# A change to a kernel

A Trainium2 kernel in Tile. Each change is traced through the code before it is run; then its result is given, and at the end why.

## The inputs

From the reference program:

~~~python
D_MODEL = 1024
BATCH = 1
SEQ = 1024
DEPTH = 1
GRID_W = 64
CTX_LEN = 256
EPS = 1e-6
N_MOD = 9
D_FF = 2816
HEAD_DIM = 64
N_Q_HEADS = 8
N_KV_HEADS = 2
GROUP = N_Q_HEADS // N_KV_HEADS
ATT_WIDTH = N_Q_HEADS * HEAD_DIM
KV_WIDTH = N_KV_HEADS * HEAD_DIM
Q_BLOCK = 128
ROPE_THETA = 10000.0
ROPE_PAIRS = HEAD_DIM // 4
ATT_SCALE = HEAD_DIM ** -0.5
HG_HEADS = 4
HG_DK = 128
HG_DV = 128
HG_WIDTH = HG_HEADS * HG_DK
HG_VWIDTH = HG_HEADS * HG_DV
HG_SCALE = HG_DK ** -0.5
CHUNK = 64
IN_SPLITS = (ATT_WIDTH, KV_WIDTH, KV_WIDTH, HG_WIDTH, HG_VWIDTH, HG_WIDTH, HG_WIDTH, HG_VWIDTH, D_MODEL, D_MODEL)
D_IN = sum(IN_SPLITS)
kernel_name = "hybrid_gqa_hgrn2_macaron_prefix_block"
_drawn_inputs = setup_inputs
def setup_inputs(seed: int = 0) -> dict:
    key = jax.random.key(seed)
    ks = jax.random.split(key, 20)
    nrm = lambda k, shape, s: jax.random.normal(k, shape, jnp.float32) * s
    gain = lambda k, shape: 1.0 + 0.02 * jax.random.normal(k, shape, jnp.float32)
    return {
        "x": nrm(ks[0], (BATCH, SEQ, D_MODEL), 1.0),
        "c": nrm(ks[1], (BATCH, D_MODEL), 1.0),
        "ctx": nrm(ks[2], (BATCH, CTX_LEN, D_MODEL), 1.0),
        "c_ctx": nrm(ks[3], (D_MODEL,), 1.0),
        "w_mod": nrm(ks[4], (DEPTH, D_MODEL, N_MOD * D_MODEL), 0.5 * D_MODEL ** -0.5),
        "b_mod": nrm(ks[5], (DEPTH, N_MOD * D_MODEL), 0.02),
        "norm_pre": gain(ks[6], (DEPTH, 3, D_MODEL)),
        "norm_post": gain(ks[7], (DEPTH, 3, D_MODEL)),
        "ffn_w_gate": nrm(ks[8], (DEPTH, 2, D_MODEL, D_FF), D_MODEL ** -0.5),
        "ffn_w_up": nrm(ks[9], (DEPTH, 2, D_MODEL, D_FF), D_MODEL ** -0.5),
        "ffn_w_down": nrm(ks[10], (DEPTH, 2, D_FF, D_MODEL), D_FF ** -0.5),
        "w_in": nrm(ks[11], (DEPTH, D_MODEL, D_IN), D_MODEL ** -0.5),
        "q_norm": gain(ks[12], (DEPTH, HEAD_DIM)),
        "k_norm": gain(ks[13], (DEPTH, HEAD_DIM)),
        "hg_lower_bound": nrm(ks[14], (2, DEPTH + 1, HG_WIDTH), 0.1),
        "hg_norm": gain(ks[15], (DEPTH, HG_DV)),
        "w_att_out": nrm(ks[16], (DEPTH, ATT_WIDTH, D_MODEL), ATT_WIDTH ** -0.5),
        "w_hg_out": nrm(ks[17], (DEPTH, HG_VWIDTH, D_MODEL), HG_VWIDTH ** -0.5),
        "w_o": nrm(ks[18], (DEPTH, D_MODEL, D_MODEL), D_MODEL ** -0.5),
    }
def setup_inputs(seed=0):
    import zlib
    import numpy as np
    out = dict(_drawn_inputs(seed))
    spreads = {}
    factors = {'ctx': 4.752,
     'norm_pre': 5.996,
     'norm_post': 7.37,
     'q_norm': 8.0,
     'k_norm': 8.0,
     'hg_lower_bound': 8.0,
     'hg_norm': 8.0}
    for name, (base, spread) in spreads.items():
        noise = np.random.default_rng([zlib.crc32(name.encode()), seed]).standard_normal(out[name].shape)
        drawn = base * np.exp(spread * noise) if base else spread * noise
        out[name] = __import__('jax').numpy.asarray(drawn.astype(out[name].dtype))
    for name, factor in factors.items():
        out[name] = (out[name] * factor).astype(out[name].dtype)
    return out
~~~

## The kernel

This version passes the check below. Parts that the changes do not touch are left out, as marked.

~~~python
from contextlib import ExitStack
import concourse.bass as bass
import concourse.tile as tile
from concourse import mybir
from concourse.masks import make_identity
from concourse._compat import with_exitstack
F32 = mybir.dt.float32
R = mybir.dt.float32r
U8 = mybir.dt.uint8
I32 = mybir.dt.int32
BF16 = mybir.dt.bfloat16
AF = mybir.ActivationFunctionType
ALU = mybir.AluOpType
AX = mybir.AxisListType
PSUM = bass.MemoryType.PSUM
DRAM = bass.MemoryType.DRAM
P = 128
D = 1024
KT = D // P
SEQ = 1024
NCTX = 256
T = SEQ + NCTX
DFF = 2816
NF = DFF // P
EPS = 1e-6
RSQRT_SEED = float(0x5F3759DF)
CHUNK = 64
NQH = 8
NKV = 2
HD = 64
NKT = T // P
KV_W = 128
HG_SCALE = 128 ** -0.5
ATT_SCALE = HD ** -0.5
HGH = 4
TOK_COLS = ((0, 256), (256, 512), (512, 768), (1280, 1536), (1536, 1792))
COL_COLS = ((768, 1280), (1792, 5376))
B_HQ, B_FF, B_FB, B_G, B_GA, B_GB = 0, 4, 8, 12, 16, 24
CH = ((0, 512), (512, 512), (1024, 256))
LAST = ((1, 256, 256),)
TAIL = 256
FULL = tuple((i, 0, n) for i, (_, n) in enumerate(CH))
def f32(ap):
    return ap.bitcast(F32)
@with_exitstack
def hybrid_block(ctx: ExitStack, tc: tile.TileContext, xT, cc, cols, w_mod, w_gate, w_up, w_down, w_tok, w_col,
                 w_mrg, w_o, q_norm, k_norm, cos_t, sin_t, mask_f, mask_b, out_t, out_e):
    nc = tc.nc
    act, dve, pool, pe, sp = nc.scalar, nc.vector, nc.gpsimd, nc.tensor, nc.sync
    const = ctx.enter_context(tc.tile_pool(name="const", bufs=1))
    up = ctx.enter_context(tc.tile_pool(name="u", bufs=1))
    stp = ctx.enter_context(tc.tile_pool(name="stage", bufs=3))
    dram = ctx.enter_context(tc.tile_pool(name="dram", bufs=1, space=DRAM))
    uc_ctx = ExitStack()
    ucp = uc_ctx.enter_context(tc.tile_pool(name="uc", bufs=1, side="right"))
    ident = const.tile([P, P], F32, name="ident")
    make_identity(nc, ident)
    ident_r = const.tile([P, P], R, name="ident_r")
    dve.tensor_copy(ident_r, ident)
    ones = const.tile([P, P], F32, name="ones")
    dve.memset(ones, 1.0)
    x1T = dram.tile([D, T], F32, name="x1T")
    x2T = dram.tile([D, SEQ], F32, name="x2T")
    q_d = dram.tile([SEQ, 512], F32, name="q_d")
    oatt_d = dram.tile([512, SEQ], F32, name="oatt_d")
    ohg_d = dram.tile([512, SEQ], F32, name="ohg_d")
    hq_d = dram.tile([512, SEQ], F32, name="hq_d")
    hg_d = dram.tile([512, SEQ], F32, name="hg_d")
    hv_d = dram.tile([T, 512], F32, name="hv_d")
    f_d = [dram.tile([512, T], F32, name=f"f{i}_d") for i in range(2)]
    gate_d = [dram.tile([D, SEQ], F32, name=f"gate{i}_d") for i in range(2)]
    uh = [(up if i < 2 else ucp).tile([P, KT, n], R, name=f"uh{i}") for i, (_, n) in enumerate(CH)]
    ul = [(up if i < 2 else ucp).tile([P, KT, n], R, name=f"ul{i}") for i, (_, n) in enumerate(CH)]
    def load_w(wp, src, a, eng=dve):
        st = stp.tile([P, 1024], F32, name="st")
        sp.dma_start(out=st, in_=src)
        hi = wp.tile([P, 1024], R, name="w")
        lo = wp.tile([P, 1024], R, name="w")
        act.copy(hi, st)
        eng.tensor_tensor(lo, st, f32(hi), op=ALU.subtract)
        return (hi.rearrange("p (a b) -> p a b", a=a), lo.rearrange("p (a b) -> p a b", a=a))
    def rows_p(ap):
        return ap.rearrange("(a p) b -> p a b", p=P)
    def term(ps, t, first, last):
        lh, ll, rh, rl = t
        pe.matmul(ps, lh, rh, start=first, stop=False)
        pe.matmul(ps, lh, rl, start=False, stop=False)
        pe.matmul(ps, ll, rh, start=False, stop=last)
    def mm3(ps, terms):
        for i, t in enumerate(terms):
            term(ps, t, i == 0, i == len(terms) - 1)
    def evac(k, dst, src):
        if k % 2:
            dve.tensor_copy(dst, src)
        else:
            act.copy(dst, src)
    col = const.tile([P, 137], F32, name="col")
    bias_c = col[:, 0:72].rearrange("p (m d) -> p m d", d=KT)
    npre = col[:, 72:96].rearrange("p (m d) -> p m d", d=KT)
    npost = col[:, 96:120].rearrange("p (m d) -> p m d", d=KT)
    lb = const.tile([P, 2, HGH], F32, name="lb")
    oml = const.tile([P, 2, HGH], F32, name="oml")
    le = const.tile([P, 2, 2, HGH], F32, name="le")
    mods = const.tile([P, 9, KT, 2], F32, name="mods")
    gpre = const.tile([P, 3, KT, 2], F32, name="gpre")
    gpost = const.tile([P, 3, KT, 2], F32, name="gpost")
    def lower_bounds(raw):
        sp.dma_start(out=raw, in_=cols[:, 121:137])
        lbr = raw.rearrange("p (a e h) -> p a e h", a=2, e=2)
        dve.tensor_tensor(lb, lbr[:, :, 0], lbr[:, :, 1], op=ALU.max)
        for e in range(2):
            dve.tensor_tensor(le[:, :, e], lbr[:, :, e], lb, op=ALU.subtract)
        act.activation(le, le, AF.Exp)
        dve.tensor_tensor(lb, le[:, :, 0], le[:, :, 1], op=ALU.add)
        dve.reciprocal(lb, lb)
        dve.tensor_tensor(lb, lb, le[:, :, 0], op=ALU.mult)
        dve.tensor_scalar(oml, lb, -1.0, 1.0, op0=ALU.mult, op1=ALU.add)
    def finish_mod(m, ds, ss):
        i, kind = divmod(m, 3)
        shape = [P, ds.stop - ds.start, ss.stop - ss.start]
        def wide(v):
            return v[:, ds].unsqueeze(2).broadcast_to(shape)
        md = mods[:, m, ds, ss]
        dve.tensor_tensor(md, md, wide(bias_c[:, m]), op=ALU.add)
        if kind == 1:
            dve.scalar_tensor_tensor(gpre[:, i, ds, ss], md, 1.0, wide(npre[:, i]), op0=ALU.add, op1=ALU.mult)
        elif kind == 2:
            dve.scalar_tensor_tensor(gpost[:, i, ds, ss], md, 1.0 if i == 1 else 0.5, wide(npost[:, i]),
                                     op0=ALU.mult, op1=ALU.mult)
    def dot(st, junk, row, out):
        dve.scalar_tensor_tensor(junk, st, 1.0, row, op0=ALU.mult, op1=ALU.mult, accum_out=out)
    def mod_first(d, s, st, split=False):
        for m in (1, 0):
            t = st()
            sp.dma_start(out=t, in_=w_mod[m * KT + d])
            to = mods[:, m, d, s:s + 1]
            if split and m == 0:
                pool.tensor_tensor(t, t, crow[s], op=ALU.mult)
                act.activation(t, t, AF.Copy, accum_out=to)
            else:
                dot(t, t, crow[s], to)
            finish_mod(m, slice(d, d + 1), slice(s, s + 1))
    def mod_stream(ms, junkp):
        halves = []
        def step(m, d):
            ss = range(2 if m < 5 else 1)
            st = stp.tile([P, D], F32, name="st")
            sp.dma_start(out=st, in_=w_mod[m * KT + d])
            if d == 0:
                halves[:] = [const.tile([P, 2, KT], F32, name="mh", bufs=2)]
# ... lines 151 to 155 left out
            if d == KT - 1:
                for s in ss:
                    dve.tensor_tensor(mods[:, m, :, s], mods[:, m, :, s], halves[0][:, s], op=ALU.add)
                finish_mod(m, slice(0, KT), slice(0, len(ss)))
        return [(lambda m=m, d=d: step(m, d)) for m in ms for d in range(KT)]
    def rsqrt(r, src, width):
        w = const.tile([P, 32], F32, name="nw", bufs=4)
        n = r.shape[-1]
        t, q = w[:, 0:n], w[:, 16:16 + n]
        dve.tensor_scalar(t, src, 1.0 / width, EPS, op0=ALU.mult, op1=ALU.add)
        ri = r.bitcast(I32)
        dve.tensor_scalar(ri, t.bitcast(I32), -0.5, RSQRT_SEED, op0=ALU.mult, op1=ALU.add)
        for _ in range(3):
            dve.scalar_tensor_tensor(q, r, -0.5, r, op0=ALU.mult, op1=ALU.mult)
            dve.tensor_tensor(q, q, t, op=ALU.mult)
            dve.scalar_tensor_tensor(r, q, 1.5, r, op0=ALU.add, op1=ALU.mult)
    class Norms:
        def __init__(self, tp, psp, nacc=2, nsq=2, nxt=3, ndg=2, dgw=256, dg='dg'):
            self.dg = dg
            self.tp, self.psp, self.bufs, self.dgw = tp, psp, dict(acc=nacc, sq=nsq, xt=nxt, dg=ndg), dgw
            self.todo = []
        def tile(self, name, n):
            return self.tp.tile([P, self.dgw if name == "dg" else 512], F32, name=name, bufs=self.bufs[name])[:, 0:n]
        def bank(self):
            return self.psp.tile([P, 512], F32, name="cb")
        def columns(self, accs, n, width):
            nt = n // P
            ps = self.bank()
            for g in range(nt):
                for j, acc in enumerate(accs):
                    pe.matmul(ps[:, g:g + 1], acc[:, g * P:(g + 1) * P], ones[:, 0:1], start=(j == 0),
                              stop=(j == len(accs) - 1))
            r = const.tile([P, 4], F32, name="rc", bufs=4)[:, 0:nt]
            rsqrt(r, ps[:, 0:nt], width)
            return r
        def diag(self, accs, n, width):
            r = self.columns(accs, n, width)
            dg = self.tile(self.dg, n)
            for g in range(n // P):
                dve.tensor_scalar(dg[:, g * P:(g + 1) * P], ident, r[:, g:g + 1], None, op0=ALU.mult)
            return dg
        def spread(self, dg, n):
            ps = self.bank()[:, 0:n]
            for g in range(n // P):
                pe.matmul(ps[:, g * P:(g + 1) * P], ones, dg[:, g * P:(g + 1) * P], start=True, stop=True)
            return ps
        def squares(self, y, c0, n, j, acc):
            yj = y[:, 2 * j:2 * j + 2, c0:c0 + n]
            sq = (acc if j == 0 else self.tile("sq", 2 * n)).rearrange("p (a b) -> p a b", a=2)
            act.activation(sq, yj, AF.Square)
            if j:
                a3 = acc.rearrange("p (a b) -> p a b", a=2)
                dve.tensor_tensor(a3, a3, sq, op=ALU.add)
        def chain(self, sub, y, post, src, dst, pre):
            i, c0, n = sub
# ... lines 211 to 213 left out
            def halves(acc):
                return [acc[:, 0:n], acc[:, n:2 * n]]
            acc = self.tile("acc", 2 * n)
# ... lines 217 to 222 left out
            acc = self.tile("acc", 2 * n) if pre is not None else None
            for j in range(nj):
                xt = self.tile("xt", 2 * n).rearrange("p (a b) -> p a b", a=2)
                sp.dma_start(out=xt, in_=rows_p(src[2 * j * P:(2 * j + 2) * P, o:o + n]))
                yj = y[:, 2 * j:2 * j + 2, c0:c0 + n]
                for e in range(2):
                    yd = yj[:, e]
                    dve.scalar_tensor_tensor(yd, yd, gpost[:, post, 2 * j + e, s:s + 1], r, op0=ALU.mult, op1=ALU.mult)
                pool.tensor_tensor(yj, yj, xt, op=ALU.add)
                if pre is not None:
                    self.squares(y, c0, n, j, acc)
            sp.dma_start(out=rows_p(dst[:, o:o + n]), in_=y[:, :, c0:c0 + n])
            if pre is not None:
# ... lines 236 to 240 left out
                for j in range(nj):
# ... lines 242 to 248 left out
                    pool.tensor_tensor(ul[i][:, 2 * j:2 * j + 2, c0:c0 + n], yj, f32(hj), op=ALU.subtract)
        def add(self, *args, **kw):
            g = self.chain(*args, **kw)
            self.todo.append([g, next(g), args[0][0]])
        def pump(self):
            for it in list(self.todo):
                it[1] -= 1
                if it[1] < 0:
                    try:
                        it[1] = next(it[0])
                    except StopIteration:
                        self.todo.remove(it)
        def drain(self, chunks=(0, 1, 2)):
            while any(it[2] in chunks for it in self.todo):
                self.pump()
    def ffn(which, chunks, heads, ends, ys, wp, hp, psA, psB, finish, start, pump, tasks=(), before=lambda sub: None):
# ... lines 265 to 267 left out
        def work():
            slots[1] += 1
            while slots[0] - len(tasks) < min(slots[0], slots[0] * slots[1] / slots[2]):
                tasks.pop(0)()
        def gu(ws, sub, k_outer=False, pump=None):
            i, c0, n = sub
            cs_ = slice(c0, c0 + n)
            acc = [[psA.tile([P, 512], F32, name="bank")[:, 0:n] for _ in range(2)] for _ in ws]
            if k_outer:
# ... lines 277 to 289 left out
            for pg, pu in acc:
                sl = hp.tile([P, 512], F32, name="sl", bufs=2)[:, 0:n]
                hh, hl = [hp.tile([P, 512], R, name="h")[:, 0:n] if i < 2 else hp.tile([P, 256], R, name="hc", bufs=4)
# ... lines 293 to 300 left out
        def down(ws, hs, sub, d, first, urgent=False):
            i, c0, n = sub
            py = psB.tile([P, 512], F32, name="y")[:, 0:n]
            mm3(py, [(w[0][:, d, :], w[1][:, d, :], h[0], h[1]) for w, h in zip(ws, hs)])
            yd = ys[i][:, d, c0:c0 + n]
            with tc.high_priority(None if urgent else 0):
                if first:
                    act.copy(yd, py)
                else:
                    dve.tensor_tensor(yd, py, yd, op=ALU.add)
        def gcol(wsrc, f):
            return load_w(wp, wsrc[which, f], KT)
        def row(f):
            return load_w(wp, w_down[which, f], KT)
        def block(b, todo):
            fs = (2 * b, 2 * b + 1)
            hs = {sub[0]: [] for sub in todo}
            for f in fs:
                w = (gcol(w_gate, f), gcol(w_up, f))
                for sub in todo:
                    hs[sub[0]] += gu([w], sub, pump=pump)
                    work()
            ws = [row(f) for f in fs]
            for d in range(0, KT, 2):
                for sub in todo:
# ... lines 326 to 330 left out
        def block_by_chunk(b, todo):
# ... lines 332 to 334 left out
            for j, sub in enumerate(todo):
# ... lines 336 to 339 left out
                hs = gu(gw, sub, k_outer=(b == 0), pump=pump)
                ws = ws or [row(f) for f in fs]
                if b == 0 and j + 1 < len(todo):
                    start(todo[j + 1][0])
# ... lines 344 to 362 left out
    w1 = w1_ctx.enter_context(tc.tile_pool(name="w1", bufs=10))
    np_ = n1_ctx.enter_context(tc.tile_pool(name="ffn1n", bufs=1, side="right"))
    psN = n1_ctx.enter_context(tc.tile_pool(name="ps1c", bufs=2, space=PSUM, side="right"))
    nrm = Norms(np_, psN, dg='sq')
    ys = [None] * 3
    for i, cm in ((1, n1_ctx), (0, y1_ctx), (2, y1_ctx)):
        yp = cm.enter_context(tc.tile_pool(name=f"ffn1y{i}", bufs=1, side="right"))
        ys[i] = yp.tile([P, KT, CH[i][1]], F32, name=f"y{i}")
    with f1_ctx:
        hp = f1_ctx.enter_context(tc.tile_pool(name="ffn1", bufs=8))
        psA = f1_ctx.enter_context(tc.tile_pool(name="ps1a", bufs=4, space=PSUM))
        psB = f1_ctx.enter_context(tc.tile_pool(name="ps1y", bufs=2, space=PSUM))
        def sl(n):
            return hp.tile([P, 512], F32, name="sl", bufs=2)[:, 0:n]
        crow = [hp.tile([P, D], F32, name=f"crow{s}", bufs=1) for s in range(2)]
        rows = {}
        def fetch(i):
            o, n = CH[i]
            for j in range(KT // 2):
                sp.dma_start(out=ys[i][:, 2 * j:2 * j + 2, :], in_=rows_p(xT[2 * j * P:(2 * j + 2) * P, o:o + n]))
        def row_norms(i):
            n = CH[i][1]
            acc = nrm.tile("acc", n)
            for d in range(KT):
                sq = acc if d == 0 else nrm.tile("sq", n)
                act.activation(sq, ys[i][:, d, :], AF.Square)
                if d:
                    dve.tensor_tensor(acc, acc, sq, op=ALU.add)
            ps = nrm.spread(nrm.diag([acc], n, D), n)
            rows[i] = nrm.tile("acc", n)
            act.copy(rows[i], ps)
        def build_u(i, before):
            o, n = CH[i]
            s = 1 if i == 2 else 0
            for d in range(KT):
                before(d)
                u32 = nrm.tile("xt", n) if i in (2,) else sl(n)
                h = uh[i][:, d, :]
                pool.tensor_tensor(u32, ys[i][:, d, :], rows[i], op=ALU.mult)
                act.activation(u32, u32, AF.Identity, bias=mods[:, 0, d, s:s + 1], scale=gpre[:, 0, d, s:s + 1])
                act.copy(h, u32)
                pool.tensor_tensor(ul[i][:, d, :], u32, f32(h), op=ALU.subtract)
        spare = ys[2].rearrange("p a b -> p (a b)").rearrange("p (t d) -> p t d", d=D)
        turn = [0]
        def stage():
            return stp.tile([P, D], F32, name="st")
        def next_spare():
            turn[0] += 1
            return spare[:, turn[0] % 2] if turn[0] % 3 else stage()
# ... lines 412 to 415 left out
                def before(d):
                    mod_first(d, 0, next_spare)
                    if d == 4:
                        fetch(1)
                    if d == 7:
                        row_norms(1)
# ... lines 422 to 426 left out
                def before(d):
                    if d == 4:
                        row_norms(2)
                    mod_first(d, 1, stage)
# ... lines 431 to 433 left out
        sp.dma_start(out=crow[0], in_=cc[0:1].partition_broadcast(P))
        sp.dma_start(out=col, in_=cols)
        act.activation(crow[0], crow[0], AF.Silu)
        fetch(0)
        def finish1(sub):
            nrm.add(sub, ys[sub[0]], 0, xT, x1T, 1)
        tasks = mod_stream((2, 3, 4, 5, 6, 7, 8), lambda: nrm.tile("sq", 512))
        ffn(0, FULL, ((1, FULL),),
# ... lines 442 to 445 left out
    def tok_cols(wp, j, eng=dve):
        return [load_w(wp, w_tok[j, e], 4, eng) for e in range(2)]
    def proj_tok(ps, ws, i, t):
        a = ws[0][0].shape[1]
        ts = slice(t * P, (t + 1) * P)
        mm3(ps, [(uh[i][:, k, ts], ul[i][:, k, ts], ws[k // a][0][:, k % a, :], ws[k // a][1][:, k % a, :])
                 for k in range(KT)])
    def proj_T(ps, w, i):
        mm3(ps, [(w[0][:, k, :], w[1][:, k, :], uh[i][:, k, :], ul[i][:, k, :]) for k in range(KT)])
    class Fillers:
        def __init__(self, wp, ep, psF, eng=dve, alt=True):
            self.alt = alt
            self.eng, self.loads, self.loaded = eng, [], 0
            self.wp, self.ep, self.psF, self.todo, self.done, self.total = wp, ep, psF, [], 0, 0
        def bank(self):
            return self.psF.tile([P, 512], F32, name="fb")
        def stage(self):
            return self.ep.tile([P, 512], F32, name="ft", bufs=2)
        def cols(self, blk, j, dst, chunks):
            box = []
            def load():
                box.append(load_w(self.wp, w_col[blk + j], KT, self.eng))
            def one(i):
                o, n = CH[i]
                ps = self.bank()[:, 0:n]
                proj_T(ps, box[0], i)
                t = self.stage()[:, 0:n]
                with tc.high_priority():
                    evac(i if self.alt else 0, t, ps)
                sp.dma_start(out=dst[j * P:(j + 1) * P, o:o + n], in_=t)
            self.add(load, [(lambda i=i: one(i)) for i in chunks])
        def hv(self, c0):
            box = []
            def load():
                box.append(tok_cols(self.wp, 3 + c0 // 256, self.eng))
            def one(i, t):
                ps = self.bank()[:, 0:256]
                proj_tok(ps, box[0], i, t)
                s = self.stage()[:, 0:256]
                with tc.high_priority():
                    evac(t, s, ps)
                o = CH[i][0] + t * P
                sp.dma_start(out=hv_d[o:o + P, c0:c0 + 256], in_=s)
            self.add(load, [(lambda i=i, t=t: one(i, t)) for i in range(3) for t in range(CH[i][1] // P)])
        def add(self, load, items):
            g = len(self.loads)
            self.loads.append(load)
            self.todo += [(g, it) for it in items]
        def prefetch(self, g):
            while self.loaded <= min(g, len(self.loads) - 1):
                self.loads[self.loaded]()
                self.loaded += 1
        def next(self):
            g, it = self.todo.pop(0)
            self.prefetch(g + 1)
            it()
        def upto(self, frac):
            self.total = max(self.total, len(self.todo) + self.done)
            while self.todo and self.done < self.total * frac:
                self.done += 1
                self.next()
    def head_rms(tp, v, nh, gain, cs, out):
        w = 2 * nh * HD
        sq = tp.tile([P, 512], F32, name="sq", bufs=2)[:, 0:w]
        sq4 = sq.rearrange("p (t h d) -> p t h d", t=2, d=HD)
        act.activation(sq4, v, AF.Square)
        ss = const.tile([P, 16], F32, name="ssh", bufs=4)[:, 0:2 * nh]
        dve.tensor_reduce(ss, sq.rearrange("p (h d) -> p h d", d=HD), axis=AX.X, op=ALU.add)
        rsqrt(ss, ss, HD)
        rb = ss.rearrange("p (t h) -> p t h", t=2).unsqueeze(3).broadcast_to([P, 2, nh, HD])
# ... lines 516 to 519 left out
        n = tp.tile([P, 512], F32, name="nn", bufs=2)[:, 0:w]
# ... lines 521 to 530 left out
        dve.tensor_tensor(out, n4, gc.unsqueeze(2).broadcast_to([P, 2, nh, HD]), op=ALU.mult)
        dve.tensor_tensor(out, out, sq4, op=ALU.add)
    with tc.tile_pool(name="mix", bufs=1, reuse_waits="tile") as mp, \
            tc.tile_pool(name="ps2a", bufs=2, space=PSUM, reuse_waits="tile") as psA, ExitStack() as att_ctx:
        qk_ctx = ExitStack()
        psQ = qk_ctx.enter_context(tc.tile_pool(name="psQ", bufs=4, space=PSUM, reuse_waits="tile"))
        qp = qk_ctx.enter_context(tc.tile_pool(name="qk", bufs=1, reuse_waits="tile"))
        def bank(dt=F32):
            return psA.tile([P, 512], dt, name="bank")
        rt = stp.tile([P, 1024], F32, name="st").rearrange("p (s t d) -> p s t d", s=2, t=8)
        gains = qp.tile([P, 2, HD], F32, name="gains")
        gcs = [qp.tile([P, 1024], F32, name=f"gcs{i}").rearrange("p (s t d) -> p s t d", s=2, t=8) for i in range(2)]
        kT = [mp.tile([P, T], R, name=f"kT{g}") for g in range(NKV)]
        vv = mp.tile([P, NKT, NKV, 2, HD], R, name="vv")
# ... lines 545 to 557 left out
        def rope(s, i, ti):
            return (gcs[s][:, 0, ti:ti + 2], gcs[s][:, 1, ti:ti + 2]) if i < 2 else None
        def pair(ws, i, t):
            ps = psQ.tile([P, 512], F32, name="qb")
            for e in range(2):
                proj_tok(ps[:, e * 256:(e + 1) * 256], ws, i, t + e)
            return ps.rearrange("p (t h d) -> p t h d", t=2, d=HD)
        def kv_pair(i, t):
            ti = CH[i][0] // P + t
            ps = pair(wkv, i, t)
            k32 = qp.tile([P, 2, NKV, HD], F32, name="k32", bufs=2)
            head_rms(qp, ps[:, :, 0:NKV], NKV, gains[:, 1], rope(1, i, ti), k32)
            khl = qp.tile([P, 2, NKV, 2, HD], R, name="khl", bufs=2)
# ... lines 571 to 573 left out
            for g in range(NKV):
                for e in range(2):
                    pe.transpose(pt[:, (2 * g + e) * P:(2 * g + e + 1) * P],
                                 khl[:, e, g].rearrange("p s d -> p (s d)"), ident_r)
            for g in range(NKV):
# ... lines 579 to 584 left out
        def q_pair(i, t, half):
            ti = CH[i][0] // P + t
            ps = pair(wq[half], i, t)
            q32 = qp.tile([P, 2, 256], F32, name="q32", bufs=2)
            head_rms(qp, ps, NQH // 2, gains[:, 0], rope(0, i, ti), q32.rearrange("p t (h d) -> p t h d", d=HD))
            sp.dma_start(out=rows_p(q_d[ti * P:(ti + 2) * P, half * 256:(half + 1) * 256]), in_=q32)
            for _ in range(2):
                nrm.pump()
# ... lines 593 to 600 left out
        psF = att_ctx.enter_context(tc.tile_pool(name="ps2f", bufs=2, space=PSUM, side="right", reuse_waits="tile"))
# ... lines 602 to 623 left out
        ap_ = att_ctx.enter_context(tc.tile_pool(name="att", bufs=1, reuse_waits="tile"))
        psO = att_ctx.enter_context(tc.tile_pool(name="ps2o", bufs=1, space=PSUM, reuse_waits="tile"))
        psS = att_ctx.enter_context(tc.tile_pool(name="psS", bufs=1, space=PSUM, reuse_waits="tile"))
        units = [(qb, h) for qb in range(4) for h in range(NQH)]
        qsrc = {}
        def load_q(n):
            qb, h = units[n]
            if h == 0:
                q32 = stp.tile([P, 1024], F32, name="st").rearrange("p (t d) -> p t d", t=2)
                sp.dma_start(out=q32, in_=q_d[qb * 256:(qb + 1) * 256, :].rearrange("(t p) d -> p t d", p=P))
                qsrc[qb] = q32
            qd = ap_.tile([P, 2, 2, 2, HD], R, name="qd", bufs=2)
# ... lines 636 to 639 left out
            for s in range(2):
                for t in range(2):
                    pe.transpose(pt[:, (s * 2 + t) * P:(s * 2 + t + 1) * P],
                                 qd[:, s, t].rearrange("p a d -> p (a d)"), ident_r)
            qT = ap_.tile([P, 512], R, name="qT", bufs=2)
            act.copy(qT, f32(pt))
            return qT
        def softmax(n, qT, t):
            g = units[n][1] // (NQH // NKV)
            S = psS.tile([P, 1536], F32, name="S")[:, 0:T]
            for c0 in range(0, T, 512):
                cs_ = slice(c0, min(c0 + 512, T))
                for s in range(2):
                    pe.matmul(S[:, cs_], qT[:, (s * 2 + t) * P:(s * 2 + t + 1) * P], kT[g][:, cs_],
                              start=(s == 0), stop=(s == 1))
            m = const.tile([P, 4], F32, name="mx", bufs=4)[:, 0:4]
            dve.reduce_max(m[:, 0:1], S, axis=AX.X)
            dve.tensor_scalar(m[:, 1:2], m[:, 0:1], -ATT_SCALE, None, op0=ALU.mult)
            pr = ap_.tile([P, T], F32, name="pr", bufs=4)
# ... lines 659 to 662 left out
        def prob_T(prob, kp):
            pt = bank()
            for a in range(2):
                kt = 2 * kp + a
                for t in range(2):
                    pe.transpose(pt[:, (a * 2 + t) * P:(a * 2 + t + 1) * P], prob[t][:, kt * P:(kt + 1) * P], ident)
            ph = ap_.tile([P, 2, 256], R, name="ph", bufs=3)
            pl = ap_.tile([P, 2, 256], R, name="pl", bufs=3)
            act.copy(ph.rearrange("p a q -> p (a q)"), pt)
            dve.tensor_tensor(pl.rearrange("p a q -> p (a q)"), pt, f32(ph).rearrange("p a q -> p (a q)"),
                              op=ALU.subtract)
            return ph, pl
        def att_v(n, po, kp, pp):
            g = units[n][1] // (NQH // NKV)
            for a in range(2):
                kt = 2 * kp + a
                v2 = vv[:, kt, g].rearrange("p s d -> p (s d)")
                pe.matmul(po, v2, pp[0][:, a], start=(kt == 0), stop=False)
                pe.matmul(po, v2, pp[1][:, a], start=False, stop=(kt == NKT - 1))
        qT = load_q(0)
        prob = [softmax(0, qT, t) for t in range(2)]
        for n, (qb, h) in enumerate(units):
# ... lines 685 to 689 left out
            po = psO.tile([P, 256], F32, name="po")
# ... lines 691 to 702 left out
            ob = ap_.tile([P, 256], F32, name="ob", bufs=2)[0:HD]
            act.copy(ob, po[HD:P, :])
            dve.tensor_tensor(ob, po[0:HD, :], ob, op=ALU.add)
            sp.dma_start(out=oatt_d[h * HD:(h + 1) * HD, qb * 256:(qb + 1) * 256], in_=ob)
            prob = nxt
# ... lines 708 to 711 left out
    wp = out_ctx.enter_context(tc.tile_pool(name="hgw", bufs=4, reuse_waits="tile"))
    ep = out_ctx.enter_context(tc.tile_pool(name="hge", bufs=1, reuse_waits="tile"))
    psF = out_ctx.enter_context(tc.tile_pool(name="ps3f", bufs=2, space=PSUM, reuse_waits="tile"))
    with tc.tile_pool(name="hg", bufs=1, reuse_waits="tile") as hp, \
            tc.tile_pool(name="psH", bufs=6, space=PSUM, reuse_waits="tile") as psH:
        fl = Fillers(wp, ep, psF, pool, False)
        for j in range(KT):
            fl.cols(B_GA, j, gate_d[0], (0, 1))
            fl.cols(B_GB, j, gate_d[1], (0, 1))
        calls = [0]
        def fill():
            calls[0] += 1
            fl.upto(calls[0] / 64)
        lower_bounds(hp.tile([P, 16], F32, name="lbr"))
        m01 = hp.tile([P, T + 1], BF16, name="m01")
        pool.memset(m01, 1.0)
        pool.memset(m01[:, 0::CHUNK], 0.0)
        masks = [hp.tile([P, 512], U8, name=f"mask{i}") for i in range(2)]
        mst = stp.tile([P, 1024], F32, name="st")
        sp.dma_start(out=mst[:, 0:512], in_=mask_f)
        sp.dma_start(out=mst[:, 512:1024], in_=mask_b)
        for i in range(2):
            dve.tensor_copy(masks[i], mst[:, i * 512:(i + 1) * 512])
        ST = [hp.tile([P, 8, P], F32, name=f"ST{i}") for i in range(2)]
        for i in range(2):
            pool.memset(ST[i], 0.0)
        def hbank():
            return psH.tile([P, 512], F32, name="hb")
        def w4(name, bufs=2):
            return hp.tile([P, SEQ], F32, name=name, bufs=bufs)
        def table(*args, **kw):
            tc.stamp_issue_order_token(act.activation(*args, **kw).ins, "tables")
        def load_head(h):
            rows = slice(h * P, (h + 1) * P)
            fs = []
            for d in range(2):
                t = hp.tile([P, T], F32, name="fs", bufs=3)
                sp.dma_start(out=t, in_=f_d[d][rows, :])
                fs.append(t)
            q = hp.tile([P, SEQ], F32, name="q", bufs=1)
            g = hp.tile([P, SEQ], F32, name="g", bufs=2)
            vt = hp.tile([P, NKT, P], F32, name="vt", bufs=2)
            sp.dma_start(out=q, in_=hq_d[rows, :])
            sp.dma_start(out=vt, in_=hv_d[:, rows].rearrange("(b p) d -> p b d", p=P))
            sp.dma_start(out=g, in_=hg_d[rows, :])
            table(fs[0], fs[0], AF.Sigmoid)
            sq = w4("sg", 1)
            table(sq, q, AF.Sigmoid)
            table(fs[1], fs[1], AF.Sigmoid)
            sg = w4("sg", 1)
            table(sg, g, AF.Sigmoid)
            tc.stamp_issue_order_token(act.preload_act_table_set("natural_log_exp_and_others").ins, "tables")
            dve.scalar_tensor_tensor(q, q, HG_SCALE, sq, op0=ALU.mult, op1=ALU.mult)
            pool.tensor_tensor(g, g, sg, op=ALU.mult)
            return fs, q, g, vt
        def prep(h, d, fs, q):
            act.activation(fs, fs, AF.Identity, scale=oml[:, d, h:h + 1], bias=lb[:, d, h:h + 1])
            k = hp.tile([P, T], F32, name="k", bufs=2)
            dve.tensor_scalar(k, fs, -1.0, 1.0, op0=ALU.mult, op1=ALU.add)
            table(fs, fs, AF.Ln)
            b = hp.tile([P, T], F32, name="b", bufs=2)
            if d == 0:
                dve.tensor_tensor_scan(b, m01[:, 0:T], fs, 0.0, op0=ALU.mult, op1=ALU.add)
            else:
                dve.tensor_tensor_scan(b[:, ::-1], m01[:, 1:T + 1][:, ::-1], fs[:, ::-1], 0.0,
                                       op0=ALU.mult, op1=ALU.add)
            mid, last = (31, 63) if d == 0 else (32, 0)
            b3 = b.rearrange("p (c t) -> p c t", t=CHUNK)
            x3 = b3[:, 0:16]
            fx = fs[:, 0:SEQ]
            dve.tensor_tensor(fx.rearrange("p (c t) -> p c t", t=CHUNK), x3,
                              x3[:, :, mid:mid + 1].broadcast_to([P, 16, CHUNK]), op=ALU.subtract)
            f, s_ = (0, 1) if d == 0 else (1, 0)
            dec = hp.tile([P, 52], F32, name="dec", bufs=2)
            em, el = dec[:, 20:36], dec[:, 36:52]
            dve.tensor_copy(dec[:, 0:20], b3[:, :, last])
            dve.tensor_copy(em, x3[:, :, mid])
            dve.tensor_tensor(el, dec[:, 0:16], em, op=ALU.subtract)
            bc = b3[:, 16:20]
            dve.tensor_tensor(bc, bc, dec[:, 16:20].unsqueeze(2).broadcast_to([P, 4, CHUNK]), op=ALU.subtract)
            act.activation(dec, dec, AF.Exp)
            qt = w4("qt")
            act.activation(qt, fx, AF.Exp)
            act.activation(fx, fx, AF.Exp, scale=-1.0)
            bx = b[:, SEQ:T]
            act.activation(bx, bx, AF.Exp, scale=-1.0)
            dec2 = hp.tile([P, 10], F32, name="dec2", bufs=2)
            dve.tensor_tensor(dec2, dec[:, 0:20:2], dec[:, 1:20:2], op=ALU.mult)
            dve.tensor_tensor(qt, qt, q, op=ALU.mult)
            dve.tensor_tensor(fx, fx, k[:, 0:SEQ], op=ALU.mult)
            dve.tensor_tensor(bx, bx, k[:, SEQ:T], op=ALU.mult)
            bf = bc[:, f::2]
            dve.tensor_tensor(bf, bf, dec[:, 16 + s_:20:2].unsqueeze(2).broadcast_to([P, 2, CHUNK]), op=ALU.mult)
            def wide(v, n):
                return v.unsqueeze(2).broadcast_to([P, n, CHUNK])
            k3, t3 = (t.rearrange("p (c t) -> p c t", t=CHUNK) for t in (fx, qt))
            q2 = hp.tile([P, 512], F32, name="q2", bufs=2)
            k1 = hp.tile([P, 512], F32, name="k1", bufs=2)
            dve.tensor_tensor(k1.rearrange("p (c t) -> p c t", t=CHUNK), k3[:, f::2], wide(el[:, f::2], 8), op=ALU.mult)
            dve.tensor_tensor(q2.rearrange("p (c t) -> p c t", t=CHUNK), t3[:, s_::2], wide(em[:, s_::2], 8),
                              op=ALU.mult)
            dve.tensor_tensor(el[:, f::2], el[:, f::2], dec[:, s_:16:2], op=ALU.mult)
            dve.tensor_tensor(em[:, s_::2], em[:, s_::2], dec[:, f:16:2], op=ALU.mult)
            dve.tensor_tensor(x3, k3, wide(el, 16), op=ALU.mult)
            qb = w4("qb", 3)
            dve.tensor_tensor(qb.rearrange("p (c t) -> p c t", t=CHUNK), t3, wide(em, 16), op=ALU.mult)
            return fx, qt, qb, b, q2, k1, dec2
        def mix(d, vt, fx, qt, qb, b, q2, k1, dec2):
            f, s_ = (0, 1) if d == 0 else (1, 0)
            ps = hbank()
            kr = slice(f * CHUNK, (f + 1) * CHUNK)
            for i in range(8):
                c_ = slice(i * CHUNK, (i + 1) * CHUNK)
                pe.matmul(ps[kr, c_], k1[:, c_], q2[:, c_], start=True, stop=True)
            act.copy(ST[d][kr, :, s_ * CHUNK:(s_ + 1) * CHUNK], ps[kr].rearrange("p (b t) -> p b t", t=CHUNK))
            ps = hbank()
            H = CHUNK // 2
            parts = ((f * H, 0, CHUNK), (s_ * H, s_ * H, H))
            for i in range(16):
                row, col = (i % 2) * CHUNK, (i // 2) * CHUNK
                for r0, t0, tn in parts:
                    c0 = i * CHUNK
                    pe.matmul(ps[row + r0:row + r0 + H, col + t0:col + t0 + tn], fx[:, c0 + r0:c0 + r0 + H],
                              qt[:, c0 + t0:c0 + t0 + tn], start=True, stop=True, tile_position=(0, row + r0))
            p3 = ps.rearrange("p (b t) -> p b t", t=CHUNK)
            m3 = masks[d].rearrange("p (b t) -> p b t", t=CHUNK)
            for j in range(2):
                for r0, t0, tn in parts:
                    rs = slice(j * CHUNK + r0, j * CHUNK + r0 + H)
                    dve.copy_predicated(ST[d][rs, :, j * CHUNK + t0:j * CHUNK + t0 + tn], m3[rs, :, t0:t0 + tn],
                                        p3[rs, :, t0:t0 + tn])
            fill()
            order = [8, 9] + list(range(8)) if d == 0 else [9, 8] + list(range(7, -1, -1))
            groups = [order[0:4], order[4:8], order[8:9]]
            Sp = hp.tile([P, 8, P], F32, name="Sp", bufs=2)
            state = []
            def to_tokens(blks):
                ps = hbank()
                for i, bk in enumerate(blks):
                    pe.transpose(ps[:, i * P:(i + 1) * P], b[:, bk * P:(bk + 1) * P], ident)
                n = len(blks) * P
                kt = hp.tile([P, 512], F32, name="kt", bufs=2)
                act.copy(kt[:, 0:n], ps[:, 0:n])
                return kt
            def update(blks, kt):
                ps = hbank()
                for i, bk in enumerate(blks):
                    pe.matmul(ps[:, i * P:(i + 1) * P], kt[:, i * P:(i + 1) * P], vt[:, bk, :], start=True, stop=True)
                for i, bk in enumerate(blks):
                    ds = ps[:, i * P:(i + 1) * P]
                    if not state:
                        nxt = hp.tile([P, P], F32, name="s0", bufs=2)
                        dve.tensor_copy(nxt, ds)
                    else:
                        nxt = Sp[:, order[len(state) + 1], :]
                        dve.scalar_tensor_tensor(nxt, state[-1], dec2[:, bk:bk + 1], ds, op0=ALU.mult, op1=ALU.add)
                    state.append(nxt)
            kts = [to_tokens(groups[0])]
            fill()
            for j in range(3):
                if j < 2:
                    kts.append(to_tokens(groups[j + 1]))
                fill()
                update(groups[j], kts[j])
            return qb, Sp
        def head_out(h, vt, g, dirs):
            rows = slice(h * P, (h + 1) * P)
            ss = hp.tile([P, 8], F32, name="ss", bufs=2)
            pss = []
            for half in range(2):
                ps = hbank()
                for i in range(4):
                    bk = half * 4 + i
                    o = ps[:, i * P:(i + 1) * P]
                    for d, (qb, Sp) in enumerate(dirs):
                        pe.matmul(o, ST[d][:, bk, :], vt[:, bk, :], start=(d == 0), stop=False)
                        pe.matmul(o, qb[:, bk * P:(bk + 1) * P], Sp[:, bk, :], start=False, stop=(d == 1))
                sq = hp.tile([P, 512], F32, name="sq", bufs=2)
                act.activation(sq, ps, AF.Square)
                dve.reduce_sum(ss[:, half * 4:half * 4 + 4], sq.rearrange("p (b e) -> p b e", e=P), axis=AX.X)
                pss.append((ps, sq))
            fill()
            r = hp.tile([P, 8], F32, name="rr", bufs=2)
            rsqrt(r, ss, P)
            for half, (ps, on) in enumerate(pss):
                dve.tensor_tensor(on.rearrange("p (b e) -> p b e", e=P), ps.rearrange("p (b e) -> p b e", e=P),
                                  r[:, half * 4:half * 4 + 4].unsqueeze(2).broadcast_to([P, 4, P]), op=ALU.mult)
            fill()
            for half, (_, on) in enumerate(pss):
                cs_ = slice(half * 512, half * 512 + 512)
                ps = hbank()
                for i in range(4):
                    pe.transpose(ps[:, i * P:(i + 1) * P], on[:, i * P:(i + 1) * P], ident)
                og = g[:, cs_]
                dve.scalar_tensor_tensor(og, ps, col[:, 120:121], og, op0=ALU.mult, op1=ALU.mult)
                sp.dma_start(out=ohg_d[rows, cs_], in_=og)
        for _ in range(4):
            fill()
        heads = [load_head(0)]
        ready = prep(0, 0, heads[0][0][0], heads[0][1])
        for h in range(HGH):
            fs, q, g, vt = heads[h]
            nxt = prep(h, 1, fs[1], q)
            dirs = [mix(0, vt, *ready)]
            if h + 1 < HGH:
                heads.append(load_head(h + 1))
                ready = prep(h + 1, 0, heads[h + 1][0][0], heads[h + 1][1])
            dirs.append(mix(1, vt, *nxt))
            head_out(h, vt, g, dirs)
    w2_ctx = ExitStack()
    wp = w2_ctx.enter_context(tc.tile_pool(name="ffn2w", bufs=12, side="right", reuse_waits="tile"))
    with tc.tile_pool(name="mrg", bufs=1, reuse_waits="tile") as mp, \
            tc.tile_pool(name="ps4m", bufs=4, space=PSUM, reuse_waits="tile") as psM:
        src = [[None, None], [None, None]]
        fl.upto(1)
        for b, dsrc in enumerate((oatt_d, ohg_d)):
            for i in range(2):
                o, n = CH[i]
                hi = mp.tile([P, 4, 512], R, name=f"h{b}{i}")
                lo = mp.tile([P, 4, 512], R, name=f"l{b}{i}")
                for k2 in range(2):
                    st = stp.tile([P, 1024], F32, name="st").rearrange("p (a b) -> p a b", a=2)
                    sp.dma_start(out=st, in_=rows_p(dsrc[k2 * 256:(k2 + 1) * 256, o:o + n]))
                    ks = slice(k2 * 2, k2 * 2 + 2)
                    act.copy(hi[:, ks], st)
                    dve.tensor_tensor(lo[:, ks], st, f32(hi[:, ks]), op=ALU.subtract)
                src[i][b] = (hi, lo)
        for d in range(KT):
            cs_ = slice(d * P, (d + 1) * P)
            wh, wl = load_w(wp, w_mrg[d], KT)
            for i in range(2):
                o, n = CH[i]
                gts = []
                for b in range(2):
                    hi, lo = src[i][b]
                    ps = psM.tile([P, 512], F32, name="bank")
                    mm3(ps, [(wh[:, 4 * b + k, :], wl[:, 4 * b + k, :], hi[:, k, :], lo[:, k, :])
                             for k in range(4)])
                    gt = mp.tile([P, 512], F32, name="gt", bufs=5)
                    sp.dma_start(out=gt, in_=gate_d[b][cs_, o:o + n])
                    act.activation(gt, gt, AF.Sigmoid)
                    dve.tensor_tensor(gt, ps, gt, op=ALU.mult)
                    gts.append(gt)
                y = gts[0]
                pool.tensor_tensor(y, y, gts[1], op=ALU.add)
                act.copy(uh[i][:, d, :], y)
                dve.tensor_tensor(ul[i][:, d, :], y, f32(uh[i][:, d, :]), op=ALU.subtract)
    out_ctx.close()
    with tc.tile_pool(name="ffn2y", bufs=1, reuse_waits="tile") as yp, \
            tc.tile_pool(name="ps4a", bufs=4, space=PSUM, reuse_waits="tile") as psA, \
            tc.tile_pool(name="ps4y", bufs=2, space=PSUM, reuse_waits="tile") as psB, \
            tc.tile_pool(name="ps4c", bufs=2, space=PSUM, reuse_waits="tile") as psC:
        ys = [yp.tile([P, KT, 512], F32, name=f"y{i}") for i in range(2)]
        def bank():
            return psA.tile([P, 512], F32, name="bank")
        with tc.tile_pool(name="ffn2", bufs=10, reuse_waits="tile") as hp, w2_ctx:
            nrm = Norms(hp, psC, nxt=4)
            for i in range(2):
# ... lines 970 to 976 left out
                for sub in ((i, 0, 256), (i, 256, 256)):
                    nrm.add(sub, ys[i], 1, x1T, x2T, 2)
            kept = {}
            def keep_residual(sub):
                if sub != (0, 0, 512):
                    return
                for i, c0, n in LAST:
                    o = CH[i][0] + c0
                    tr = [bank() for _ in range(4)]
                    for q in range(2):
                        st = stp.tile([P, 1024], F32, name="st").rearrange("p (a b) -> p a b", a=4)
                        sp.dma_start(out=st, in_=rows_p(x2T[4 * q * P:4 * (q + 1) * P, o:o + n]))
                        for a in range(4):
                            for t in range(2):
                                pe.transpose(tr[2 * t + q][:, a * P:(a + 1) * P], st[:, a, t * P:(t + 1) * P], ident)
                    kept[c0] = [hp.tile([P, 512], F32, name="xk", bufs=4) for _ in range(4)]
                    for k in range(4):
                        evac(k, kept[c0][k], tr[k])
            def close_out(sub):
# ... lines 996 to 998 left out
                acc = nrm.tile("acc", 2 * n)
                tr = [bank() for _ in range(4)]
                for j in range(KT // 2):
                    nrm.squares(y, c0, n, j, acc)
                    for e in range(2):
# ... lines 1004 to 1006 left out
                        for t in range(2):
                            pe.transpose(tr[2 * t + d // 4][:, d % 4 * P:(d % 4 + 1) * P], yd[:, t * P:(t + 1) * P], ident)
                r = nrm.columns([acc[:, 0:n], acc[:, n:2 * n]], n, D)
                for k, xk in enumerate(kept[c0]):
                    t, half = divmod(k, 2)
                    dve.scalar_tensor_tensor(xk, tr[k], r[:, t:t + 1], xk, op0=ALU.mult, op1=ALU.add)
                    sp.dma_start(out=out_e[t * P:(t + 1) * P, half * 512:(half + 1) * 512], in_=xk)
            def finish2(sub):
                if sub in LAST:
                    close_out(sub)
                else:
                    nrm.add(sub, ys[sub[0]], 2, x2T, out_t, None)
            ffn(1, FULL[:2], ((2, FULL[0:1]), (2, FULL[1:2])), ((((0, 0, 512),),), (((1, 0, 256), (1, 256, 256)),)),
                ys, wp, hp, psA, psB, finish2, lambda i: None, nrm.pump, before=keep_residual)
            nrm.drain()
def consts():
    import numpy as np
    inv = (np.float32(10000.0) ** (-np.arange(16, dtype=np.float32) / np.float32(16))).astype(np.float32)
    row = np.repeat(np.arange(16, dtype=np.float32), 64)[:, None] * inv
    col = np.tile(np.arange(64, dtype=np.float32), 16)[:, None] * inv
    cos = np.concatenate([np.cos(row), np.cos(row), np.cos(col), np.cos(col)], axis=-1).astype(np.float32)
    sin = np.concatenate([-np.sin(row), np.sin(row), -np.sin(col), np.sin(col)], axis=-1).astype(np.float32)
    r = np.arange(128)[:, None] % CHUNK
    t = np.arange(512)[None, :] % CHUNK
    mf = (r <= t).astype(np.float32)
    mb = (r >= t).astype(np.float32)
    return {"cos_t": cos, "sin_t": sin, "mask_f": mf, "mask_b": mb}
def layout(a):
    import numpy as np
    def lines(*vs):
        return np.concatenate([v.reshape(-1, P) for v in vs]).T
    def cols(w, n=P):
        k, m = w.shape
        return w.reshape(k // P, P, m // n, n).transpose(2, 1, 0, 3)
# ... lines 1041 to 1059 left out
def kernel(**inputs):
    import numpy as np
    import concourse.bacc as bacc
    from concourse.bass_utils import run_bass_kernel_spmd
    nc = bacc.Bacc("TRN2", target_bir_lowering=False, num_devices=1, dynamic_dma_scratch_size=1024)
    arrays = {f"in_{k}": a for k, a in layout({k: np.asarray(a) for k, a in inputs.items()}).items()}
    args = [nc.dram_tensor(k, a.shape, mybir.dt.from_np(a.dtype), kind="ExternalInput").ap()
            for k, a in arrays.items()]
    out_t = nc.dram_tensor("out_0", (D, SEQ - TAIL), F32, kind="ExternalOutput").ap()
    out_e = nc.dram_tensor("out_1", (TAIL, D), F32, kind="ExternalOutput").ap()
# ... lines 1070 to 1075 left out
~~~

## The check

Each version is built for the chip and then run in the instruction-level simulator with its race detector on. The run must end, and the outputs must be finite and agree with the reference within bounds. A version can fail by a data race, a semaphore race, a deadlock, NaN or inf, wrong values, a read of memory that it has not written, or a refusal by the build. The simulator fills memory that was never written with NaN and refuses most reads of bytes that still belong to an earlier tile. Tile gives a tile its slot at its first write; tiles of one tag take their slots in the order in which the code first writes them, while other ready work may be reordered; a deadlock over slots is found when the kernel is built.

## Change 1, to the kernel above

~~~diff
--- before.py
+++ after.py
@@ -825,21 +825,14 @@
                 pe.matmul(ps[kr, c_], k1[:, c_], q2[:, c_], start=True, stop=True)
             act.copy(ST[d][kr, :, s_ * CHUNK:(s_ + 1) * CHUNK], ps[kr].rearrange("p (b t) -> p b t", t=CHUNK))
             ps = hbank()
-            H = CHUNK // 2
-            parts = ((f * H, 0, CHUNK), (s_ * H, s_ * H, H))
             for i in range(16):
-                row, col = (i % 2) * CHUNK, (i // 2) * CHUNK
-                for r0, t0, tn in parts:
-                    c0 = i * CHUNK
-                    pe.matmul(ps[row + r0:row + r0 + H, col + t0:col + t0 + tn], fx[:, c0 + r0:c0 + r0 + H],
-                              qt[:, c0 + t0:c0 + t0 + tn], start=True, stop=True, tile_position=(0, row + r0))
-            p3 = ps.rearrange("p (b t) -> p b t", t=CHUNK)
-            m3 = masks[d].rearrange("p (b t) -> p b t", t=CHUNK)
+                rs = slice((i % 2) * CHUNK, (i % 2 + 1) * CHUNK)
+                c_ = slice(i * CHUNK, (i + 1) * CHUNK)
+                pe.matmul(ps[rs, (i // 2) * CHUNK:(i // 2 + 1) * CHUNK], fx[:, c_], qt[:, c_], start=True, stop=True)
             for j in range(2):
-                for r0, t0, tn in parts:
-                    rs = slice(j * CHUNK + r0, j * CHUNK + r0 + H)
-                    dve.copy_predicated(ST[d][rs, :, j * CHUNK + t0:j * CHUNK + t0 + tn], m3[rs, :, t0:t0 + tn],
-                                        p3[rs, :, t0:t0 + tn])
+                rs = slice(j * CHUNK, (j + 1) * CHUNK)
+                dve.copy_predicated(ST[d][rs, :, rs], masks[d][rs].rearrange("p (b t) -> p b t", t=CHUNK),
+                                    ps[rs].rearrange("p (b t) -> p b t", t=CHUNK))
             fill()
             order = [8, 9] + list(range(8)) if d == 0 else [9, 8] + list(range(7, -1, -1))
             groups = [order[0:4], order[4:8], order[8:9]]
@@ -876,6 +869,8 @@
             return qb, Sp
         def head_out(h, vt, g, dirs):
             rows = slice(h * P, (h + 1) * P)
+            both = hp.tile([P, 8, P], F32, name="both")
+            dve.tensor_tensor(both, ST[0], ST[1], op=ALU.add)
             ss = hp.tile([P, 8], F32, name="ss", bufs=2)
             pss = []
             for half in range(2):
@@ -883,8 +878,8 @@
                 for i in range(4):
                     bk = half * 4 + i
                     o = ps[:, i * P:(i + 1) * P]
+                    pe.matmul(o, both[:, bk, :], vt[:, bk, :], start=True, stop=False)
                     for d, (qb, Sp) in enumerate(dirs):
-                        pe.matmul(o, ST[d][:, bk, :], vt[:, bk, :], start=(d == 0), stop=False)
                         pe.matmul(o, qb[:, bk * P:(bk + 1) * P], Sp[:, bk, :], start=False, stop=(d == 1))
                 sq = hp.tile([P, 512], F32, name="sq", bufs=2)
                 act.activation(sq, ps, AF.Square)
~~~

### Trace

1. The diff, in order.
 - Hunk 1 (`mix`): the two-part matmuls, which skipped one 32x32 corner per chunk, become one 64x64 matmul per chunk. `tile_position`, `H`, `parts`, `p3` and `m3` go. It touches one `hb` bank, `fx`, `qt`.
 - Hunk 1, second half: four `copy_predicated` per call become two, each over 64 partitions and 64 columns. It touches `ST[d]`, `masks[d]`, `ps`.
 - Hunk 2 (`head_out`): a new tag `both`, `[P, 8, P]` F32, one slot, filled by a DVE add of `ST[0]` and `ST[1]`.
 - Hunk 3: the `ST[d]` matmuls, two per block, become one matmul on `both`.

2. Matmul shapes. For i=0, `rs`=0:64, output columns 0:64, `fx[:, 0:64]` stationary, `qt[:, 0:64]` moving. For i=7, rows 64:128, columns 192:256. For i=15, rows 64:128, columns 448:512. K=128, M=64, N=64; all offsets stay inside one 2 KiB bank and within `SEQ`=1024 (i=15 ends at 1024). Output starts at partition 0 or 64, legal column positions. Every one of 128x512 elements is written, so the wider predicated copies read no unwritten PSUM.

3. `start=True` clears has_written for the bank on the written quadrants. Every matmul in this bank is a complete group with `stop=True`; nothing accumulates later, so clearing bits (data stays, by the Trainium skill's PSUM page) costs nothing.

4. Do the predicated copies cover the right places? j=0: `ST[d][0:64, :, 0:64]`, mask rows 0:64 viewed as 8 blocks of 64, `ps[0:64]` likewise. j=1: rows and columns 64:128. Shapes are (64, 8, 64) on all three. Mask true means r<=t for d=0, r>=t for d=1. Below the mask `ST` keeps the zero from `pool.memset(ST[i], 0.0)`. The off-diagonal block is written by the untouched `act.copy(ST[d][kr, ...])`. In value terms the selected elements are as before.

5. What values stand in the corner that used to be skipped? For d=0, `parts` was ((0,0,64),(32,32,32)): keys 32..63 against queries 0..31 were left out. The new matmul computes them. `qt` holds q·exp(b_t − b_31) and `fx` holds k·exp(−(b_s − b_31)), so each term is q·k·exp(b_t − b_s). b is a running sum of ln f, restarted at each chunk by `m01`, and it falls. For t=0, s=63 the exponent is the sum of 63 values of −ln f.

6. How large is that with these inputs? `hg_lower_bound` is 0.1·8 = 0.8 in spread, so the difference of its two entries has spread about 1.13. Over 2·512 = 1024 channel-directions the lowest lies near −3.7, so `lb` is near 0.024 there and ln f can fall to about −3.7. `norm_pre` is scaled by 5.996, and modulation widens it, so the gate pre-activation has spread near 6.7. Roughly a quarter of steps sit at the floor, and another fifth give −1 to −3. Mean −ln f is near 1.5 in such a channel.

7. Sums by hand: 63·1.5 is about 95, with a chunk-to-chunk spread of about 1.5·sqrt(63) = 12. Over sixteen chunks the largest reaches about 115 to 120. FP32 ends at exp(88.7). The factor q·k is of order 0.1 to 1 (HG_SCALE is 0.088 against q of several), which removes two or three from the exponent. So products in the corner pass FLT_MAX, and channels with lower bounds a little higher do so too.

8. Does that already happen in the passing code? There the exponents are halves: at most about 31 or 32 steps from `mid`, mean 48, spread 8.5, so about 75 in a bad chunk; `qt` and `fx` separately stay finite. The retained parts hold masked elements only within one 32-step half, again at most 31 steps. The dropped corner is exactly where a masked product spans up to 63 steps. For d=1, `parts` was ((32,0,64),(0,0,32)): keys 0..31 against queries 32..63 were skipped, the same growth backwards.

9. Where do the infinities go? The PE sums 128 channels in FP32 into PSUM; q carries either sign, so a sum can be +inf, −inf, or NaN when both meet. `dve.copy_predicated` then reads the whole 64x64 block, that corner included. The mask is false there, so a pure select leaves `ST` zero and nothing need reach `both`. The value is non-finite on the way, however, and is now an operand of a DVE instruction; before, neither the matmul wrote it nor the copies read it. The check counts finite values, and this is a non-finite intermediate.

10. `both`, correctness. `ST[0]` has its cross block at rows 0:64, columns 64:128; `ST[1]` at rows 64:128, columns 0:64; diagonals sum at t=s. The matmul is linear, so both^T·vt equals the sum of the two old products to rounding. The group becomes start on `both`, then d=0 and d=1 `qb` with stop at d=1: three matmuls, one start, one stop.

11. `both`, order. `head_out` is traced after both `mix` calls, so the add reads completed `ST`. The next head's `mix(0)` is traced after it and its writes to `ST[0]` depend on the add. One slot: head h+1's add waits for head h's matmuls, which wait on nothing of head h+1. No cycle arises.

12. Space, in bytes per partition, `hg` pool: fs 15360, q 4096, g 8192, vt 10240, sg 4096, k 10240, b 10240, qt 8192, qb 12288, q2 and k1 8192, Sp 8192, kt 4096, s0 1024, sq 4096, ST 8192, m01 2592, masks 1024, small ones (lbr, dec, dec2, ss, rr) 768, together 121120; with `both` 125216. Add u 65536, stage 12288, hgw 16384, hge 4096, const about 4352: 227872. Active size is 229376; less the 1024 scratch gives 228352. It fits by a few hundred bytes on the printed tiles, provided `uc`, `w1`, `ffn1n` and the `ffn1y` pools have closed, whose closing lines are not printed. Left-out lines of `mod_stream`, `ffn` and others could add const tiles; not guessed at.

13. Weighing. Shapes, slots and order hold. The space sum is tight but closes on what is printed. The certain new event is the masked corner entering the matmul with exponents up to about 115 under the scaled lower bounds and norms, which depends on data, not schedule. The forecast is inf or NaN on the way, in the `hb` bank read by `copy_predicated`; the residual chance of passing is that a masked-out value is never examined.

Verdict before the run: it produces NaN or inf (chance of passing: 23 in 100).

### Result

The version produced NaN or inf.

~~~text
NonfiniteError: hb_14565 has 28 nonfinite elements, 0.08544921875%
~~~

## Why change 1 failed

Another version passed the same check. Against the failing version:

~~~diff
--- before.py
+++ after.py
@@ -825,14 +825,21 @@
                 pe.matmul(ps[kr, c_], k1[:, c_], q2[:, c_], start=True, stop=True)
             act.copy(ST[d][kr, :, s_ * CHUNK:(s_ + 1) * CHUNK], ps[kr].rearrange("p (b t) -> p b t", t=CHUNK))
             ps = hbank()
+            H = CHUNK // 2
+            parts = ((f * H, 0, CHUNK), (s_ * H, s_ * H, H))
             for i in range(16):
-                rs = slice((i % 2) * CHUNK, (i % 2 + 1) * CHUNK)
-                c_ = slice(i * CHUNK, (i + 1) * CHUNK)
-                pe.matmul(ps[rs, (i // 2) * CHUNK:(i // 2 + 1) * CHUNK], fx[:, c_], qt[:, c_], start=True, stop=True)
+                row, col = (i % 2) * CHUNK, (i // 2) * CHUNK
+                for r0, t0, tn in parts:
+                    c0 = i * CHUNK
+                    pe.matmul(ps[row + r0:row + r0 + H, col + t0:col + t0 + tn], fx[:, c0 + r0:c0 + r0 + H],
+                              qt[:, c0 + t0:c0 + t0 + tn], start=True, stop=True, tile_position=(0, row + r0))
+            p3 = ps.rearrange("p (b t) -> p b t", t=CHUNK)
+            m3 = masks[d].rearrange("p (b t) -> p b t", t=CHUNK)
             for j in range(2):
-                rs = slice(j * CHUNK, (j + 1) * CHUNK)
-                dve.copy_predicated(ST[d][rs, :, rs], masks[d][rs].rearrange("p (b t) -> p b t", t=CHUNK),
-                                    ps[rs].rearrange("p (b t) -> p b t", t=CHUNK))
+                for r0, t0, tn in parts:
+                    rs = slice(j * CHUNK + r0, j * CHUNK + r0 + H)
+                    dve.copy_predicated(ST[d][rs, :, j * CHUNK + t0:j * CHUNK + t0 + tn], m3[rs, :, t0:t0 + tn],
+                                        p3[rs, :, t0:t0 + tn])
             fill()
             order = [8, 9] + list(range(8)) if d == 0 else [9, 8] + list(range(7, -1, -1))
             groups = [order[0:4], order[4:8], order[8:9]]
~~~

The new `pe.matmul(ps[rs, ...], fx[:, c_], qt[:, c_], ...)` forms every key-query pair of a 64-step chunk. In code, `qt` carries exp(b_t − b_mid) and `fx` exp(−(b_s − b_mid)), so a pair weighs exp(b_t − b_s). For d=0 the corner of keys 32 to 63 against queries 0 to 31 lies outside `mask_f` and spans up to 63 steps of −ln f. Above about 88.7 that exceeds FP32.

28 / 0.0008544921875 = 32768 = 64 × 512, the size of `ps[rs]` in the wide `copy_predicated`. The only other `hb` read of that size, the `act.copy` from `ps[kr]`, also stands in the passing version. So the wide copy likely met the values; the message names no instruction.

The repair's `parts` neither computes nor reads that corner; masked pairs left span at most 31 steps. It removes the overflow for these inputs without dropping a needed term; wider inputs are not run. The rule, that a non-finite value read on the way fails, comes from the check and the message.

A chip is probably unharmed: the mask is false in that corner, so a plain select leaves the zeros of `ST`. That rests on the code's use of `copy_predicated`.

On a chip. Only the checker objects to this; by the code and the pages no harm to the result on a chip follows (not run).

The trace in hindsight. The forecast was right. Step 5 decided it by finding the corner and its 63-step exponent; step 8 showed why `parts` had protected the same `fx` and `qt`. Steps 6 and 7 estimate the size from the input spreads; the message confirms that overflow occurred but not their 115 to 120. The result settles step 13's doubt whether a masked-out value is examined. Step 12's total of 227872 bytes recounts correctly; it left pool closings and const tiles unseen, and the passing version keeps `both`, so that space, order and sum of `ST` hold under the check.

To carry over. When a change merges split matmuls over factored exponentials, work out the largest exponent in each newly computed corner that an instruction then reads, including corners that a later mask discards, because this check rejects non-finite values that are read on the way.
